# A change to a kernel

A Trainium2 kernel in raw Bass. Each change is traced through the code before it is run; then its result is given, and at the end why.

## The inputs

From the reference program:

~~~python
D_MODEL = 1024
BATCH = 1
SEQ = 1024
DEPTH = 2
GRID_W = 64
CTX_LEN = 256
Q_BLOCK = 128
ROPE_BASE = 10000.0
RMS_EPS = 1e-6
LN_EPS = 1e-5
MLA_HEADS = 8
MLA_Q_LORA = 384
MLA_KV_LORA = 256
MLA_NOPE = 64
MLA_ROPE = 32
MLA_V = 64
MLA_QK = MLA_NOPE + MLA_ROPE
MLA_SCALE = MLA_QK ** -0.5
HEAD_DIM = 64
GQA_HEADS = 8
GQA_KV_HEADS = 2
GQA_GROUP = GQA_HEADS // GQA_KV_HEADS
GQA_SCALE = HEAD_DIM ** -0.5
MIX_WIDTH = MLA_HEADS * MLA_V + GQA_HEADS * HEAD_DIM
IN_SPLITS = (MLA_Q_LORA,
             MLA_Q_LORA + MLA_KV_LORA,
             MLA_Q_LORA + MLA_KV_LORA + MLA_ROPE,
             MLA_Q_LORA + MLA_KV_LORA + MLA_ROPE + GQA_HEADS * HEAD_DIM,
             MLA_Q_LORA + MLA_KV_LORA + MLA_ROPE + (GQA_HEADS + GQA_KV_HEADS) * HEAD_DIM)
IN_COLS = MLA_Q_LORA + MLA_KV_LORA + MLA_ROPE + (GQA_HEADS + 2 * GQA_KV_HEADS) * HEAD_DIM
N_GROUPS = 4
EXPERTS_PER_GROUP = 8
N_EXPERTS = N_GROUPS * EXPERTS_PER_GROUP
TOP_K = 2
D_FF_EXPERT = 512
MOE_BLOCK = 128
def setup_inputs(seed: int = 0) -> dict:
    key = jax.random.key(seed)
    ks = jax.random.split(key, 26)
    f32 = jnp.float32
    L, D = DEPTH, D_MODEL
    def nrm(k, shape, scale):
        return jax.random.normal(k, shape, f32) * scale
    return {
        "x": nrm(ks[0], (BATCH, SEQ, D), 1.0),
        "c": nrm(ks[1], (BATCH, D), 1.0),
        "ctx": nrm(ks[2], (BATCH, CTX_LEN, D), 1.0),
        "c_ctx": nrm(ks[3], (D,), 1.0),
        "w_ada": nrm(ks[4], (L, D, 6 * D), D ** -0.5),
        "b_ada": nrm(ks[5], (L, 6 * D), 0.02),
        "w_in": nrm(ks[6], (L, D, IN_COLS), D ** -0.5),
        "g_q_a": 1.0 + nrm(ks[7], (L, MLA_Q_LORA), 0.02),
        "w_q_b": nrm(ks[8], (L, MLA_Q_LORA, MLA_HEADS * MLA_QK), MLA_Q_LORA ** -0.5),
        "g_kv_a": 1.0 + nrm(ks[9], (L, MLA_KV_LORA), 0.02),
        "w_kv_b": nrm(ks[10], (L, MLA_KV_LORA, MLA_HEADS * (MLA_NOPE + MLA_V)), MLA_KV_LORA ** -0.5),
        "g_gqa_q": 1.0 + nrm(ks[11], (L, HEAD_DIM), 0.02),
        "g_gqa_k": 1.0 + nrm(ks[12], (L, HEAD_DIM), 0.02),
        "w_o": nrm(ks[13], (L, MIX_WIDTH, D), MIX_WIDTH ** -0.5 * BETA),
        "ln1_g": 1.0 + nrm(ks[14], (L, D), 0.02),
        "ln1_b": nrm(ks[15], (L, D), 0.02),
        "w_router_grp": nrm(ks[16], (L, D, N_GROUPS), D ** -0.5),
        "b_router_grp": nrm(ks[17], (L, N_GROUPS), 0.01),
        "w_router_exp": nrm(ks[18], (L, D, N_EXPERTS), D ** -0.5),
        "b_router_exp": nrm(ks[19], (L, N_EXPERTS), 0.01),
        "w_gate": nrm(ks[20], (L, N_EXPERTS, D, D_FF_EXPERT), D ** -0.5),
        "w_up": nrm(ks[21], (L, N_EXPERTS, D, D_FF_EXPERT), D ** -0.5),
        "w_down": nrm(ks[22], (L, N_EXPERTS, D_FF_EXPERT, D), D_FF_EXPERT ** -0.5 * BETA),
        "ln2_g": 1.0 + nrm(ks[23], (L, D), 0.02),
        "ln2_b": nrm(ks[24], (L, D), 0.02),
    }
def setup_inputs(seed=0):
    import zlib
    import numpy as np
    out = dict(_drawn_inputs(seed))
    spreads = {}
    factors = {'ctx': 4.284,
     'g_q_a': 8.0,
     'g_kv_a': 8.0,
     'g_gqa_q': 8.0,
     'g_gqa_k': 8.0,
     'b_router_grp': 8.0,
     'b_router_exp': 6.266}
    for name, (base, spread) in spreads.items():
        noise = np.random.default_rng([zlib.crc32(name.encode()), seed]).standard_normal(out[name].shape)
        drawn = base * np.exp(spread * noise) if base else spread * noise
        out[name] = __import__('jax').numpy.asarray(drawn.astype(out[name].dtype))
    for name, factor in factors.items():
        out[name] = (out[name] * factor).astype(out[name].dtype)
    return out
~~~

## The kernel

This version passes the check below. Parts that the changes do not touch are left out, as marked.

~~~python
import numpy as np
import concourse.bass as bass
from concourse import mybir
from contextlib import ExitStack, contextmanager
F32 = mybir.dt.float32
I32 = mybir.dt.int32
F32R = mybir.dt.float32r
ALU = mybir.AluOpType
ACT = mybir.ActivationFunctionType
AX = mybir.AxisListType
P = 128
D = 1024
SEQ = 1024
CTX = 256
DEPTH = 2
KC = D // P
CT = CTX // P
LT = SEQ // P
NT = CT + LT
# ... lines 20 to 23 left out
H_MLA, QLORA, KVLORA, NOPE, ROPE, VD = 8, 384, 256, 64, 32, 64
QK = NOPE + ROPE
MLA_SCALE = QK ** -0.5
H_GQA, H_KV, HD = 8, 2, 64
GQA_SCALE = HD ** -0.5
HEADS = H_MLA + H_GQA
# ... lines 30 to 43 left out
        self.eng, self.sem, self.base, self.n = eng, sem, 0, 0
# ... lines 45 to 66 left out
        new_semaphore = cx.enter_context(semaphores(nc))
# ... lines 68 to 81 left out
        block = cx.enter_context(nc.Block())
# ... lines 83 to 98 left out
        def _(act):
            act.dma_start(ccol[:, 0, :], A["c_ctx"].rearrange("(p a) -> p a", a=KC)).then_inc(small, 16)
            act.dma_start(ccol[:, 1, :], A["c"][0].rearrange("(p a) -> p a", a=KC)).then_inc(small, 16)
            act.dma_start(brow[:, :], A["b_ada"].rearrange("l n -> (l n)").partition_broadcast(2)).then_inc(small, 16)
            act.dma_start(S["x_s"][0:CTX, :], A["ctx"][0]).then_inc(copied, 16)
            act.dma_start(S["x_s"][CTX:CTX + SEQ, :], A["x"][0]).then_inc(copied, 16)
            act.wait_ge(small, 49)
            nc.scalar.activation(scol[:, :, :].rearrange("p a s -> p s a"), ccol[:, :, :], ACT.Silu).then_inc(silu_done, 1)
            act.wait_ge(copied, 33)
# ... lines 108 to 123 left out
        def _(dve):
            dve.wait_ge(small, 49)
            for layer in range(DEPTH):
                with dve.Fori(0, per) as i:
                    for u in range(BUF):
                        dve.wait_ge(mm_done, (i + layer * per) * BUF + u + 2)
                        cols = bass.ds((i * BUF + u) * NW + layer * 6 * D, NW)
                        nc.vector.tensor_tensor(row[:, cols], ps[0:2, u, :], brow[:, cols], ALU.add).then_inc(evac, 1)
def projections(nc, A, S, C, layer):
    last_layer = layer == DEPTH - 1
    ZW = Z_ALL // 3
    with ExitStack() as cx:
        new_semaphore = cx.enter_context(semaphores(nc))
        def sb(name, shape, dt=F32):
            return cx.enter_context(nc.sbuf_tensor(f"{name}{layer}", shape, dt))
        def sem(name, start=1):
            return new_semaphore(f"{name}{layer}", start)
# ... lines 141 to 172 left out
        tp = [cx.enter_context(nc.psum_tensor(f"tp{b}_{layer}", [P, 4, P], F32)) for b in range(2)]
# ... lines 174 to 177 left out
        t_full, freed, hi_done = sem("t_full"), [sem("freed0"), sem("freed1")], sem("hi_done")
# ... lines 179 to 184 left out
        block = cx.enter_context(nc.Block())
# ... lines 186 to 245 left out
        def _(act):
# ... lines 247 to 269 left out
            def part_b1(t, g):
# ... lines 271 to 278 left out
                kv = up[:, 2, :].rearrange("p (h d) -> p h d", h=4)
# ... lines 280 to 312 left out
        def _(dve):
            ch = Chain(dve, dve_step)
            def turn(dst, src, heads, half, table, tile):
# ... lines 316 to 336 left out
            def part_b1(t, g):
# ... lines 338 to 345 left out
                kv = up[:, 0, :].rearrange("p (h d) -> p h d", h=4)
# ... lines 347 to 410 left out
        def _(pe):
            ident = C["ident"]
            def bank_free(b, n):
                pe.wait_ge(freed[b], n + 1)
            def part_x(t, taken):
                pe.wait_ge(x_loaded, 16 * (t + 1) + 1)
                for b in range(2):
# ... lines 418 to 420 left out
                    ins.then_inc(t_full, 1)
            def groups(jobs, taken, between=None):
                for n, job in enumerate(jobs):
# ... lines 424 to 427 left out
                    ins.then_inc(t_full, 1)
# ... lines 429 to 466 left out
            def part_heads(t, taken, between=None):
# ... lines 468 to 471 left out
                kk = gk2[:, :, :, :, :].bitcast(F32).rearrange("p a h b d -> p (a h b d)")
                groups([[(k_tok[:, h, :], QK) for h in range(4)], [(k_tok[:, h, :], QK) for h in range(4, 8)],
                           [(q_tok[:, h, :], QK) for h in range(4)], [(q_tok[:, h, :], QK) for h in range(4, 8)],
                           [(gg[:, bass.ts(j, P)], P) for j in range(4)], [(gg[:, bass.ts(j, P)], P) for j in range(4, 8)],
                           [(kk[:, bass.ts(j, P)], P) for j in range(2)], [(kk[:, bass.ts(j, P)], P) for j in range(2, 4)]], taken, between)
# ... lines 477 to 481 left out
            with pe.Fori(1, NT) as t:
                taken = 1 + 6 * (t - 1)
                part_x(t, taken)
                part_z(t, 0, taken)
                part_b1(t - 1, taken + 1)
                part_up(t - 1, taken + 1)
                part_z(t, 1)
                part_heads(t - 1, taken + 2, lambda k: part_z(t, 2, chunks=[k]))
            taken = 1 + 6 * (NT - 1)
# ... lines 491 to 723 stand in the diff
    dve.wait_ge(ch.sem, ch.base + ch.n + 1)
    nc.vector.memset(filler, 0.0)
    rstd = rs_wait(nc.vector.bn_aggr(mv[:, :], stats[:, :, :]))
    ch.link(nc.vector.tensor_scalar(u[:, :], u[:, :], mv[:, 0:1], rstd, ALU.subtract, ALU.mult))
    ch.link(nc.vector.tensor_tensor(u[:, :], u[:, :], gain, ALU.mult))
    return nc.vector.tensor_tensor(out, u[:, :], bias, ALU.add)
def pool_rstd(nc, pool, C, mv, veps, rstd, mv_ready, eps_done, rstd_ready, t):
    pool.wait_ge(mv_ready, t + 2)
    nc.gpsimd.tensor_tensor(veps[:, :], mv[:, 1:2], C["eps"][:, 15:16], ALU.add).then_inc(eps_done, 1)
    pool.wait_ge(eps_done, t + 2)
    nc.gpsimd.tensor_tensor(rstd[:, :], veps[:, :], C["mhalf"][:, 0:1], ALU.pow).then_inc(rstd_ready, 1)
def mix_and_route(nc, A, S, C, LG, layer, stream):
    first, end = (0, CT) if stream == 0 else (CT, NT)
    n_tiles = end - first
    NR = NGRP + NE
    name = f"{'ctx' if stream == 0 else 'lat'}{layer}"
    with ExitStack() as cx:
        new_semaphore = cx.enter_context(semaphores(nc))
        def sb(n, shape):
            return cx.enter_context(nc.sbuf_tensor(f"mr_{n}_{name}", shape, F32))
        def sem(n, start=1):
            return new_semaphore(f"mr_{n}_{name}", start)
# ... lines 746 to 749 left out
        ot = sb("ot", [P, KC, P])
# ... lines 751 to 761 left out
        tp = [cx.enter_context(nc.psum_tensor(f"mr_tp{b}_{name}", [P, 4, P], F32)) for b in range(2)]
        mp = cx.enter_context(nc.psum_tensor(f"mr_mp_{name}", [P, D], F32))
        rp = cx.enter_context(nc.psum_tensor(f"mr_rp_{name}", [P, 512], F32))
        w_loaded, v_loaded, o_loaded, x_loaded = sem("w_loaded"), sem("v_loaded", 0), sem("o_loaded"), sem("x_loaded")
        t_full, t_act, t_dve = sem("t_full"), sem("t_act"), sem("t_dve")
        o_taken = sem("o_taken")
        mix_full, r_full, steps = sem("mix_full"), sem("r_full"), sem("steps")
        mv_ready, eps_done, rstd_ready = sem("mv_ready"), sem("eps_done"), sem("rstd_ready")
        x1_ready, h_ready, out_stored = sem("x1_ready"), sem("h_ready"), sem("out_stored")
        block = cx.enter_context(nc.Block())
        STEPS = 9
# ... lines 773 to 775 left out
        def _(sp):
            def load(t):
                sp.dma_start(ot[:, :, :], S["o_s"][bass.ds(t + first, 1)].rearrange("a p c n -> p (a c) n")).then_inc(o_loaded, 16)
            load(0)
            sp.dma_start(w_o[:, :, :], A["w_o"][layer].rearrange("(a p) n -> p a n", p=P)).then_inc(w_loaded, 16)
            with sp.Fori(1, n_tiles) as t:
                sp.wait_ge(o_taken, t + 1)
                load(t)
        @block.gpsimd
        def _(pool):
            for n, part in enumerate((2, 3, 4)):
                c0 = layer * 6 * D + part * D
                pool.dma_start(bc[:, n, :], S["ada"][stream, c0:c0 + D].partition_broadcast(P)).then_inc(v_loaded, 16)
            pool.dma_start(bc[:, 3, :], A["ln1_g"][layer].partition_broadcast(P)).then_inc(v_loaded, 16)
            pool.dma_start(bc[:, 4, :], A["ln1_b"][layer].partition_broadcast(P)).then_inc(v_loaded, 16)
            pool.dma_start(w_r[:, :, 0:NGRP], A["w_router_grp"][layer].rearrange("(a p) n -> p a n", p=P)).then_inc(v_loaded, 16)
            pool.dma_start(w_r[:, :, NGRP:NR], A["w_router_exp"][layer].rearrange("(a p) n -> p a n", p=P)).then_inc(v_loaded, 16)
            pool.dma_start(b_r[:, 0:NGRP], A["b_router_grp"][layer].partition_broadcast(P)).then_inc(v_loaded, 16)
            pool.dma_start(b_r[:, NGRP:NR], A["b_router_exp"][layer].partition_broadcast(P)).then_inc(v_loaded, 16)
# ... lines 795 to 797 left out
        def _(act):
# ... lines 799 to 807 left out
            def store(t):
                act.wait_ge(x1_ready, t + 2)
                act.dma_start(row(S["x_s"], t), x1[:, :]).then_inc(out_stored, 16)
                act.wait_ge(h_ready, t + 2)
                act.dma_start(row(S["h_s"], t), h[:, :]).then_inc(out_stored, 16)
# ... lines 813 to 829 left out
                        ins = nc.tensor.transpose(tp[b][:, k, :], src[:, bass.ts(4 * b + k, P)], C["ident"][:, :])
# ... lines 831 to 897 left out
def routing(nc, S, C, R, layer):
    t0 = 0 if layer < DEPTH - 1 else CT
# ... lines 900 to 902 left out
    with ExitStack() as cx:
        new_semaphore = cx.enter_context(semaphores(nc))
        def sb(n, shape, dt=F32):
            return cx.enter_context(nc.sbuf_tensor(f"rt_{n}{layer}", shape, dt))
        def sem(n, start=1):
            return new_semaphore(f"rt_{n}{layer}", start)
# ... lines 909 to 937 left out
        block = cx.enter_context(nc.Block())
        LG = R["lg"][:, t0:NT, :]
        @block.sync
        def _(sp):
            for k, tile in T.items():
                sp.dma_start(tile[(slice(None),) * len(tile.shape)], C["dram"][k]).then_inc(tables, 16)
            sp.dma_start(h[:, :, :], S["h_s"][t0 * P:NT * P, :].rearrange("(t p) n -> p t n", p=P)).then_inc(h_loaded, 16)
        @block.scalar
        def _(act):
            act.wait_ge(shifted, 2)
            nc.scalar.activation(ex[:, :, :], ex[:, :, :], ACT.Exp).then_inc(exps, 1)
            act.wait_ge(shifted, 3)
            nc.scalar.activation(e2[:, :], e2[:, :], ACT.Exp).then_inc(exps, 1)
        @block.tensor
        def _(pe):
            pe.wait_ge(cnt_ready, 2)
            for j in range(nt):
                for i in range(j):
                    nc.tensor.matmul(pp[:, j * NE:(j + 1) * NE], C["ones"][:, :], cnt[:, i, :], start=(i == 0), stop=False)
                nc.tensor.matmul(pp[:, j * NE:(j + 1) * NE], C["tri"][:, :], cnt[:, j, :], start=(j == 0), stop=True)
            for i in range(nt):
                ins = nc.tensor.matmul(tt[:, 0:NE], C["ones"][:, :], cnt[:, i, :], start=(i == 0), stop=(i == nt - 1))
            ins.then_inc(prefix_done, 1)
# ... lines 961 to 1024 left out
        def _(pool):
            pool.wait_ge(h_loaded, 17)
            for k in range(TOPK):
                pool.wait_ge(idx_ready, k + 2)
                for t in range(nt):
                    pool.indirect_dma_start(S["xb"][:, :], bass.IndirectOffsetOnAxis(R["idx"][:, k, t:t + 1], 0),
                                            h[:, t, :], None, bounds_check=S["xb"].shape[0] - 1).then_inc(scattered, 16)
            pool.wait_ge(scattered, 16 * TOPK * nt)
def experts(nc, A, S, C, R, layer):
    nb = n_blocks(NT if layer < DEPTH - 1 else LT)
    turns = (nb + 1) // 2
    FC = FF // P
    with ExitStack() as cx:
        new_semaphore = cx.enter_context(semaphores(nc))
        def sb(n, shape):
            return cx.enter_context(nc.sbuf_tensor(f"ex_{n}{layer}", shape, F32))
        def sem(n, start=1):
            return new_semaphore(f"ex_{n}{layer}", start)
# ... lines 1043 to 1056 left out
        g_loaded, u_loaded, d_loaded = ([sem(f"{n}_loaded{u}") for u in range(2)] for n in "gud")
# ... lines 1058 to 1062 left out
        block = cx.enter_context(nc.Block())
# ... lines 1064 to 1081 left out
        def _(pool):
            n = filled(pool)
            rows = S["xb"].rearrange("(b p) n -> b p n", p=P)
# ... lines 1085 to 1107 left out
                        ins = nc.tensor.transpose(tx[k][:, c, :], xb[:, u, bass.ts(4 * k + c, P)], C["ident"][:, :])
# ... lines 1109 to 1131 left out
                            ins = nc.tensor.transpose(th[:, c, :], hm[:, bass.ts(c, P)], C["ident"][:, :])
# ... lines 1133 to 1181 left out
def combine(nc, A, S, C, R, layer, out):
    last = layer == DEPTH - 1
    t0 = CT if last else 0
    nt = NT - t0
    with ExitStack() as cx:
        new_semaphore = cx.enter_context(semaphores(nc))
        def sb(n, shape):
            return cx.enter_context(nc.sbuf_tensor(f"cb_{n}{layer}", shape, F32))
        def sem(n, start=1):
            return new_semaphore(f"cb_{n}{layer}", start)
# ... lines 1192 to 1204 left out
        block = cx.enter_context(nc.Block())
        STEPS = 7
        @block.gpsimd
        def _(pool):
            for t in range(nt):
                for k in range(TOPK):
                    pool.indirect_dma_start(y[k][:, t, :], None, S["xb"][:, :],
                                            bass.IndirectOffsetOnAxis(R["idx"][:, k, t:t + 1], 0),
                                            bounds_check=S["xb"].shape[0] - 1).then_inc(gathered[t], 16)
            for t in range(nt):
                pool_rstd(nc, pool, C, mv, veps, rstd, mv_ready, eps_done, rstd_ready, t)
        @block.sync
        def _(sp):
# ... lines 1218 to 1223 left out
            dst = (out[0] if last else S["x_s"]).rearrange("(t p) n -> t p n", p=P)
            with sp.Fori(0, nt) as t:
# ... lines 1226 to 1228 left out
                sp.dma_start(dst[bass.ds(t, 1)].rearrange("a p n -> p (a n)"), x2[:, :]).then_inc(out_stored, 16)
            sp.wait_ge(out_stored, 16 * nt + 1)
        @block.vector
        def _(dve):
            ch = Chain(dve, steps)
            dve.wait_ge(w_loaded, 65)
            for gate, first, n in ((0, 0, CT), (1, CT, LT)):
                if last and gate == 0:
                    continue
                done = 0 if last else first
                for i in range(n):
# ... lines 1240 to 1249 left out
                    nc.vector.scalar_tensor_tensor(u[:, :], xt[:, :], ALPHA, u[:, :], ALU.mult, ALU.add).then_inc(x_used, 1)
# ... lines 1251 to 1260 left out
def backbone(nc, A, consts, out, stop=None):
    S = {}
    def dram(name, shape):
        S[name] = nc.dram_tensor(name, shape, F32, kind="Internal").ap()
# ... lines 1265 to 1272 left out
    dram("v_s", [NT * P, (H_MLA + H_KV) * VD])
    dram("xb", [(NBP + 3) * P, D])
    with ExitStack() as cx:
        C = {k: cx.enter_context(nc.sbuf_tensor(f"c_{k}", list(consts[k].shape), F32)) for k in CONSTS}
        C["dram"] = consts
        C["xb_zeroed"] = cx.enter_context(nc.semaphore("xb_zeroed"))
        R = {"lg": cx.enter_context(nc.sbuf_tensor("logits", [P, NT, NGRP + NE], F32)),
             "wt": cx.enter_context(nc.sbuf_tensor("weights", [P, TOPK, NT], F32)),
             "idx": cx.enter_context(nc.sbuf_tensor("slots", [P, TOPK, NT], I32)),
             "blk": cx.enter_context(nc.sbuf_tensor("blocks", [P, NB + 3], I32))}
        loaded = cx.enter_context(nc.semaphore("consts_loaded"))
        with nc.Block() as block:
            @block.sync
            def _(sp):
                for k in CONSTS:
                    n = len(consts[k].shape)
                    at = (slice(None),) * n
                    sp.dma_start(C[k][at], consts[k]).then_inc(loaded, 16)
                sp.wait_ge(loaded, 16 * len(CONSTS))
        modulation(nc, A, S)
        if stop == "ada":
            return S
        for layer in range(DEPTH):
            with nc.sbuf_tensor(f"zeros{layer}", [P, D if layer == 0 else 8], F32) as zeros:
                C["zeros"] = zeros
# ... lines 1298 to 1314 stand in the diff
                mix_and_route(nc, A, S, C, R["lg"], layer, 0)
            mix_and_route(nc, A, S, C, R["lg"], layer, 1)
            if stop == "mix":
                return S
            routing(nc, S, C, R, layer)
            if stop == "route":
                return S
            experts(nc, A, S, C, R, layer)
# ... lines 1323 to 1326 left out
_INS = ["x", "c", "ctx", "c_ctx", "w_ada", "b_ada", "w_in", "g_q_a", "w_q_b", "g_kv_a", "w_kv_b", "g_gqa_q", "g_gqa_k",
        "w_o", "ln1_g", "ln1_b", "w_router_grp", "b_router_grp", "w_router_exp", "b_router_exp",
        "w_gate", "w_up", "w_down", "ln2_g", "ln2_b"]
def constants():
    f = np.float32
    i = np.arange(P)
    c = {"ident": np.eye(P, dtype=f), "tri": (i[:, None] < i[None, :]).astype(f), "ones": np.ones((P, P), f),
# ... lines 1334 to 1336 left out
    def all_rows(v):
        return np.ascontiguousarray(np.broadcast_to(np.asarray(v, f), (P,) + np.shape(v)))
# ... lines 1339 to 1345 left out
    for name, dim in (("rope_mla", ROPE), ("rope_gqa", HD)):
        half = dim // 2
# ... lines 1348 to 1374 left out
~~~

## The check

Each version is built for the chip and then run in the instruction-level simulator with its race detector on. The run must end, and the outputs must be finite and agree with the reference within bounds. A version can fail by a data race, a semaphore race, a deadlock, NaN or inf, wrong values, a read of memory that it has not written, or a refusal by the build. The simulator fills memory that was never written with NaN and refuses most reads of bytes that still belong to an earlier tile.

## Change 1, to the kernel above

~~~diff
--- before.py
+++ after.py
@@ -491,233 +491,359 @@
             part_b1(NT - 1, taken)
             part_up(NT - 1, taken)
             part_heads(NT - 1, taken + 1)
-def load_keys_values(nc, S, KV, sp):
-    for j in range(H_MLA // 2):
-        for n in range(2):
-            sp.dma_start(KV["k_mla"][n][:, 2 * j:2 * j + 2, :].bitcast(F32),
-                         S["k_mla"][n, :, 2 * j:2 * j + 2, :]).then_inc(KV["k_loaded"][j], 16)
-        if j == 0:
-            sp.dma_start(KV["v"][:, :, :], S["v_s"].rearrange("(t p) n -> p t n", p=P)).then_inc(KV["v_loaded"], 16)
-    sp.dma_start(KV["k_gqa"][:, :, :].bitcast(F32), S["k_gqa"]).then_inc(KV["k_loaded"][H_MLA // 2], 16)
-def attention(nc, S, C, KV, layer, tiles, kb, name):
-    first, last_tile = tiles
-    turns = (last_tile - first) // 2
-    UNITS, STEPS = HEADS // 2, 2 * HEADS
-    GRP = [(0, 4), (4, 7), (7, 10)] if kb == 10 else [(0, kb)]
-    assert GRP[-1][1] == kb
-    NG = len(GRP)
-    PIECES = [(a, min(a + 512, kb * P)) for a in range(0, kb * P, 512)]
-    SHARE = [range(kb * i // 4, kb * (i + 1) // 4) for i in range(4)]
+def attention(nc, S, C, layer):
+    G0 = H_MLA // 2
+    first_layer = layer < DEPTH - 1
+    U = []
+    for pair in range(HEADS // 2):
+        if first_layer:
+            U.append((pair, 0, CT, CT))
+        for half in range(2):
+            U.append((pair, CT + half * LT // 2, LT // 2, NT))
+    LATENT = [u for u in range(len(U)) if U[u][3] == NT]
+    AT = [sum(unit[3] for unit in U[:u]) for u in range(len(U) + 1)]
+    PT, QR = 6, 5
+    SC = [(0, 512), (512, 1024), (1024, 1280)]
+    def place(u):
+        return U[u] + (U[u][2] * P,)
+    def ahead(u, k):
+        if U[u][3] != NT:
+            return []
+        n = LATENT.index(u)
+        if k < 6 and n + 1 < len(LATENT):
+            return [(LATENT[n + 1], k + 2)] + ([(u + 1, k - 2)] if k >= 2 and U[u + 1][3] == CT else [])
+        if k >= 8 and n + 2 < len(LATENT):
+            return [(LATENT[n + 2], k - 8)]
+        return []
+    def turned(u, k):
+        if U[u][3] != NT:
+            return []
+        n = LATENT.index(u)
+        if k == 6 and n + 1 < len(LATENT):
+            return ([u + 1] if U[u + 1][3] == CT else []) + [LATENT[n + 1]]
+        return []
+    early = [0, 1] if first_layer else [0]
+    begun = [(v, s) for v in early for s in range(2 * U[v][2])] + [(LATENT[1], s) for s in range(2)]
+    T_BEFORE = {(v, s): early.index(v) for v in early for s in range(2 * U[v][2])}
+    T_BEFORE.update({(LATENT[1], s): len(early) for s in range(2)})
+    turns = list(early)
+    for u in range(len(U)):
+        for k in range(U[u][3]):
+            turns += turned(u, k)
+            begun += ahead(u, k)
+            T_BEFORE.update({vs: len(turns) for vs in ahead(u, k)})
+    A_NO = {vs: n for n, vs in enumerate(begun)}
+    T_NO = {v: n for n, v in enumerate(turns)}
+    assert len(A_NO) == len(begun) == sum(2 * unit[2] for unit in U) and len(T_NO) == len(U)
+    def rows_set(u):
+        return 16 * sum(2 * U[w][2] for w in range(u % QR, u + 1, QR))
+    def first_values(u):
+        return 4 if u and U[u - 1][3] != NT else 3
     with ExitStack() as cx:
         new_semaphore = cx.enter_context(semaphores(nc))
         def sb(n, shape, dt=F32):
-            return cx.enter_context(nc.sbuf_tensor(f"{n}_{name}{layer}", shape, dt))
-        def sem(n, start=1):
-            return new_semaphore(f"{n}_{name}{layer}", start)
-        qm = [sb(f"qm{n}", [QK, 2, H_MLA, P], F32R) for n in range(2)]
-        qg = sb("qg", [P, 2, H_GQA, P], F32R)
-        pr = sb("pr", [P, 2, kb * P])
-        pt = sb("pt", [P, 2, kb, 2, 2 * P])
-        nmax = sb("nmax", [P, 2])
-        rsum = sb("rsum", [P, 8])
-        rinv = sb("rinv", [P, 4])
-        diag = sb("diag", [P, 4, P])
-        ot = sb("ot", [P, 2, P])
-        sc = cx.enter_context(nc.psum_tensor(f"sc_{name}{layer}", [P, 2, 1536], F32))
-        tp = cx.enter_context(nc.psum_tensor(f"tp_{name}{layer}", [P, 4, P], F32))
-        op = cx.enter_context(nc.psum_tensor(f"op_{name}{layer}", [P, 2, 2 * P], F32))
-        qm_loaded, qg_loaded, o_stored, o_left = sem("qm_loaded"), sem("qg_loaded"), sem("o_stored", 0), sem("o_left")
-        s_full, max_done, exp_done = sem("s_full"), sem("max_done"), sem("exp_done")
-        t_full, t_dve, t_act = sem("t_full"), sem("t_dve"), sem("t_act")
-        inv_done, diag_done = sem("inv_done"), sem("diag_done")
-        v_done, r_full, r_out, o_out = sem("v_done"), sem("r_full"), sem("r_out"), sem("o_out")
-        rb = sb("rb", [P, 2 * P])
+            return cx.enter_context(nc.sbuf_tensor(f"at_{n}{layer}", shape, dt))
+        def sem(n):
+            return new_semaphore(f"at_{n}{layer}", 0)
+        km = sb("km", [P, 2, 2, 2, NT * P], F32R)
+        kg = sb("kg", [P, H_KV, NT * P], F32R)
+        kl = sb("kl", [P, H_KV, NT * P], F32R)
+        va = sb("va", [P, NT, (H_MLA + H_KV) * VD])
+        q = sb("q", [P, QR, 2, 4, 2, P], F32R)
+        pt = sb("pt", [P, PT, 2, 512])
+        acc = sb("acc", [P, 2, 2, 512])
+        raw = sb("raw", [P, 512])
+        ot = sb("ot", [P, 2, 4, P])
+        nm = sb("nm", [P, 3, 8])
+        nmT = sb("nmT", [8, 2, P], F32R)
+        rinv = sb("rinv", [P, 2, 8])
+        st = cx.enter_context(nc.psum_tensor(f"at_st{layer}", [P, 2, 2, 512], F32))
+        sc = cx.enter_context(nc.psum_tensor(f"at_sc{layer}", [P, 1536], F32))
+        op = cx.enter_context(nc.psum_tensor(f"at_op{layer}", [P, 512], F32))
+        k_loaded, g_loaded, v_loaded = [sem(f"k_loaded{s}") for s in range(2)], sem("g_loaded"), sem("v_loaded")
+        q_loaded, row_set = [sem(f"q_loaded{s}") for s in range(QR)], [sem(f"row_set{s}") for s in range(QR)]
+        ones_set, s_full, exp_done = sem("ones_set"), sem("s_full"), sem("exp_done")
+        a_full, max_done, nm_full, nm_out = sem("a_full"), sem("max_done"), sem("nm_full"), sem("nm_out")
+        v_done, acc_done, op_taken = sem("v_done"), sem("acc_done"), sem("op_taken")
+        r_full, inv_done, spread, ot_ready, o_stored = sem("r_full"), sem("inv_done"), sem("spread"), sem("ot_ready"), sem("o_stored")
         block = cx.enter_context(nc.Block())
-        N_DVE = min(NG, 2)
-        def place(n):
-            return n // 4, n % 4 // 2, n % 2
+        def sums_done(u):
+            return sum(unit[3] - 1 for unit in U[:u + 1])
         @block.sync
         def _(sp):
-            def q_rows(t, n):
-                return S["q_mla"][bass.ds(2 * t + first, 2), n].rearrange("a p h n -> p a h n")
-            def body(t):
-                if not isinstance(t, int):
-                    sp.wait_ge(s_full, STEPS * (t - 1) + 2 * H_MLA + 1)
-                for n in range(2):
-                    for a in range(2):
-                        sp.dma_start(qm[n][:, a].bitcast(F32), S["q_mla"][bass.ds(2 * t + (first + a), 1), n]
-                                     .rearrange("a p h n -> p (a h) n")).then_inc(qm_loaded, 16)
-                if not isinstance(t, int):
-                    sp.wait_ge(s_full, STEPS * t + 1)
-                for a in range(2):
-                    sp.dma_start(qg[:, a].bitcast(F32), S["q_gqa"][bass.ds(2 * t + (first + a), 1)]
-                                 .rearrange("a p h n -> p (a h) n")).then_inc(qg_loaded, 16)
-                if isinstance(t, int) and KV["fresh"]:
-                    load_keys_values(nc, S, KV, sp)
-            body(0)
-            if turns > 1:
-                with sp.Fori(1, turns) as t:
-                    body(t)
+            def load_q(u):
+                pair, t0, na, kb, nq = place(u)
+                s = u % QR
+                for x in range(2):
+                    if pair < G0:
+                        src = S["q_mla"][t0:t0 + na, x, :, 2 * pair:2 * pair + 2, :]
+                        dst = q[0:QK, s, x, 0:na]
+                    else:
+                        h = 2 * (pair - G0)
+                        rows = P if x == 0 else HD
+                        src = S["q_gqa"][t0:t0 + na, 0:rows, h:h + 2, :]
+                        dst = q[0:rows, s, x, 0:na]
+                    sp.dma_start(dst.rearrange("p a h n -> p a (h n)").bitcast(F32),
+                                 src.rearrange("a p h n -> p a (h n)")).then_inc(q_loaded[s], 16)
+            def load_k(pair):
+                for x in range(2):
+                    sp.dma_start(km[0:QK, pair % 2, x].bitcast(F32), S["k_mla"][x, :, 2 * pair:2 * pair + 2, :]).then_inc(k_loaded[pair % 2], 16)
+            def set_row(v):
+                pair, t0, na, kb, nq = place(v)
+                at, x = (QK, 0) if pair < G0 else (HD, 1)
+                sp.wait_ge(nm_out, T_NO[v] + 1)
+                for n in range(2 * na):
+                    sp.dma_start(q[at:at + 1, v % QR, x, n // 2, n % 2, :].bitcast(F32),
+                                 nmT[n:n + 1, T_NO[v] % 2, :].bitcast(F32)).then_inc(row_set[v % QR], 16)
+            def store(u):
+                pair, t0, na, kb, nq = place(u)
+                sp.wait_ge(ot_ready, u + 1)
+                sp.dma_start(S["o_s"][t0:t0 + na, :, pair, :].rearrange("a p n -> p a n"), ot[:, u % 2, 0:na, :]).then_inc(o_stored, 16)
+            load_q(0)
+            load_k(0)
+            load_q(1)
+            load_q(2)
+            sp.dma_start(va[:, :, :], S["v_s"].rearrange("(t p) n -> p t n", p=P)).then_inc(v_loaded, 16)
+            load_k(1)
+            load_q(3)
+            sp.dma_start(kg[:, :, :].bitcast(F32), S["k_gqa"][:, 0:H_KV, :]).then_inc(g_loaded, 16)
+            sp.dma_start(kl[0:HD, :, :].bitcast(F32), S["k_gqa"][0:HD, H_KV:2 * H_KV, :]).then_inc(g_loaded, 16)
+            for v in early:
+                set_row(v)
+            for u in range(len(U)):
+                pair = U[u][0]
+                if u > 0:
+                    sp.wait_ge(s_full, AT[u])
+                if u + 4 < len(U):
+                    load_q(u + 4)
+                if pair and U[u - 1][0] != pair and pair + 1 < G0:
+                    load_k(pair + 1)
+                if u > 0:
+                    store(u - 1)
+                for k in range(U[u][3]):
+                    for v in turned(u, k):
+                        set_row(v)
+            store(len(U) - 1)
+            sp.wait_ge(o_stored, 16 * len(U))
         @block.tensor
         def _(pe):
-            def scores(t, n, pieces):
-                unit, hh, a = place(n)
-                h = 2 * unit + hh
-                if pieces[0] == 0:
-                    if n % 4 == 0:
-                        if h < H_MLA:
-                            pe.wait_ge(KV["k_loaded"][unit], 33)
-                        if h == 0:
-                            pe.wait_ge(qm_loaded, 64 * (t + 1) + 1)
-                        if h == H_MLA:
-                            pe.wait_ge(KV["k_loaded"][H_MLA // 2], 17)
-                            pe.wait_ge(qg_loaded, 32 * (t + 1) + 1)
-                    pe.wait_ge(exp_done, STEPS * t + max(n - 1, 0) + 1)
-                if h < H_MLA:
-                    pairs = [(qm[x][:, a, h, :], KV["k_mla"][y][:, h, :]) for x, y in ((0, 0), (0, 1), (1, 0))]
+            def begin(v, s):
+                pair, t0, na, kb, nq = place(v)
+                a, h, n = s // 2, s % 2, A_NO[v, s]
+                if s == 0:
+                    pe.wait_ge(q_loaded[v % QR], 32 * (v // QR + 1))
+                    if pair < G0:
+                        pe.wait_ge(k_loaded[pair % 2], 32 * (pair // 2 + 1))
+                    else:
+                        pe.wait_ge(g_loaded, 32)
+                if n:
+                    pe.wait_ge(max_done, n)
+                if T_BEFORE[v, s]:
+                    pe.wait_ge(nm_out, T_BEFORE[v, s])
+                if pair < G0:
+                    qq, kk = q[0:QK, v % QR, 0, a, h, :], km[0:QK, pair % 2, 0, h, :]
                 else:
-                    g = h - H_MLA
-                    pairs = [(qg[:, a, g, :], KV["k_gqa"][:, x * H_KV + g // (H_GQA // H_KV), :]) for x in range(2)]
-                for p in pieces:
-                    lo, hi = PIECES[p]
-                    for m, (q, k) in enumerate(pairs):
-                        ins = nc.tensor.matmul(sc[:, n % 2, lo:hi], q, k[:, lo:hi], start=(m == 0), stop=(m == len(pairs) - 1))
-                if pieces[-1] == len(PIECES) - 1:
-                    ins.then_inc(s_full, 1)
-            def transposes(t, n, g):
-                if g == 0:
-                    pe.wait_ge(exp_done, STEPS * t + n + 2)
-                    pe.wait_ge(t_dve, N_DVE * (STEPS * t + n) + 1)
-                elif g == 1:
-                    pe.wait_ge(t_act, STEPS * t + n + 2)
-                else:
-                    pe.wait_ge(t_dve, N_DVE * (STEPS * t + n) + g)
-                lo, hi = GRP[g]
-                for k in range(lo, hi):
-                    ins = nc.tensor.transpose(tp[:, k - lo, :], pr[:, n % 2, k * P:(k + 1) * P], C["ident"][:, :])
-                ins.then_inc(t_full, 1)
-            def values(t, unit, blocks):
-                if 0 in blocks:
-                    if unit == 0:
-                        pe.wait_ge(KV["v_loaded"], 17)
-                    pe.wait_ge(t_dve, N_DVE * (STEPS * t + 4 * unit + 4) + 1)
-                    if NG == 3:
-                        pe.wait_ge(t_act, STEPS * t + 4 * unit + 5)
-                    pe.wait_ge(o_out, UNITS * t + unit + 1)
-                for k in blocks:
-                    for hh in range(2):
-                        h = 2 * unit + hh
-                        col = h if h < H_MLA else H_MLA + (h - H_MLA) // (H_GQA // H_KV)
-                        ins = nc.tensor.matmul(op[VD * hh:VD * hh + VD, 0, :], KV["v"][:, k, col * VD:(col + 1) * VD],
-                                               pt[:, unit % 2, k, hh, :], start=(k == 0), stop=(k == kb - 1))
-                if kb - 1 in blocks:
-                    ins.then_inc(v_done, 1)
-            def sums(t, unit):
-                pe.wait_ge(diag_done, UNITS * t + unit + 2)
-                for a in range(2):
-                    for hh in range(2):
-                        ins = nc.tensor.matmul(op[VD * hh:VD * hh + VD, 1, a * P:(a + 1) * P], C["ones"][:, 0:VD],
-                                               diag[:, 2 * hh + a, :], start=True, stop=True)
+                    qq, kk = q[0:HD, v % QR, 0, a, h, :], kg[0:HD, (pair - G0) // 2, :]
+                for lo, hi in SC:
+                    if lo < kb * P:
+                        hi = min(hi, kb * P)
+                        ins = nc.tensor.matmul(sc[:, lo:hi], qq, kk[:, lo:hi], start=True, stop=True)
+                ins.then_inc(a_full, 1)
+            def turn(v):
+                na = U[v][2]
+                pe.wait_ge(max_done, A_NO[v, 2 * na - 1] + 1)
+                if T_NO[v]:
+                    pe.wait_ge(nm_out, T_NO[v])
+                nc.tensor.transpose(sc[0:2 * na, 1280:1408], nm[:, v % 3, 0:2 * na], C["ident"][:, :]).then_inc(nm_full, 1)
+            def scores(u, k):
+                pair, t0, na, kb, nq = place(u)
+                s, j = u % QR, AT[u] + k
+                if k == 0:
+                    pe.wait_ge(row_set[s], rows_set(u))
+                if j >= 2:
+                    pe.wait_ge(exp_done, j - 1)
+                keys = slice(k * P, (k + 1) * P)
+                for h in range(2):
+                    if pair < G0:
+                        K = km[:, pair % 2, :, h, keys]
+                        passes = [(K[0:QK + 1, 0], q[0:QK + 1, s, 0, 0:na, h, :]), (K[0:QK, 0], q[0:QK, s, 1, 0:na, h, :]),
+                                  (K[0:QK, 1], q[0:QK, s, 0, 0:na, h, :])]
+                    else:
+                        kv = (pair - G0) // 2
+                        passes = [(kg[:, kv, keys], q[:, s, 0, 0:na, h, :]), (kl[0:HD + 1, kv, keys], q[0:HD + 1, s, 1, 0:na, h, :])]
+                    for m, (kk, qq) in enumerate(passes):
+                        ins = nc.tensor.matmul(st[:, j % 2, h, 0:nq], kk, qq, start=(m == 0), stop=(m == len(passes) - 1))
+                ins.then_inc(s_full, 1)
+            def values(u, k):
+                pair, t0, na, kb, nq = place(u)
+                j = AT[u] + k
+                if j == 0:
+                    pe.wait_ge(v_loaded, 16)
+                if k == 0 and u > 0:
+                    pe.wait_ge(ot_ready, u)
+                pe.wait_ge(exp_done, j + 1)
+                for h in range(2):
+                    col = 2 * pair + h if pair < G0 else H_MLA + (pair - G0) // 2
+                    ins = nc.tensor.matmul(op[VD * h:VD * h + VD, 0:nq], va[:, k, col * VD:(col + 1) * VD],
+                                           pt[:, j % PT, h, 0:nq], start=(k == 0), stop=(k == kb - 1))
+                ins.then_inc(v_done, 1)
+            def sums(u):
+                na = U[u][2]
+                pe.wait_ge(acc_done, sums_done(u))
+                pe.wait_ge(op_taken, u + 1)
+                for a in range(na):
+                    for h in range(2):
+                        ins = nc.tensor.matmul(op[:, 2 * (2 * a + h):2 * (2 * a + h) + 2], acc[:, u % 2, h, a * P:(a + 1) * P],
+                                               C["ones"][:, 0:2], start=True, stop=True)
                 ins.then_inc(r_full, 1)
-            with pe.Fori(0, turns) as t:
-                every = list(range(len(PIECES)))
-                scores(t, 0, every)
-                scores(t, 1, every)
-                for n in range(STEPS):
-                    for i in range(3):
-                        if i < NG:
-                            transposes(t, n, i)
-                        if n + 2 < STEPS and i < len(PIECES):
-                            scores(t, n + 2, [i])
-                    if n >= 4:
-                        if SHARE[n % 4]:
-                            values(t, n // 4 - 1, SHARE[n % 4])
-                        if n % 4 == 3:
-                            sums(t, n // 4 - 1)
-                values(t, UNITS - 1, range(kb))
-                sums(t, UNITS - 1)
+            def broadcast(u):
+                na = U[u][2]
+                pe.wait_ge(inv_done, u + 1)
+                for a in range(na):
+                    for h in range(2):
+                        ins = nc.tensor.matmul(op[VD * h:VD * h + VD, a * P:(a + 1) * P],
+                                               rinv[:, u % 2, 2 * a + h:2 * a + h + 1].to_broadcast([P, VD]),
+                                               C["ident"][:, :], start=True, stop=True)
+                ins.then_inc(spread, 1)
+            pe.wait_ge(ones_set, 3)
+            for v in early:
+                for s in range(2 * U[v][2]):
+                    begin(v, s)
+                turn(v)
+            for s in range(2):
+                begin(LATENT[1], s)
+            for u in range(len(U)):
+                kb = U[u][3]
+                f = first_values(u)
+                for k in range(kb):
+                    scores(u, k)
+                    for v in turned(u, k):
+                        turn(v)
+                    for v, s in ahead(u, k):
+                        begin(v, s)
+                    if k == 0 and u > 0 and f == 3:
+                        for i in range(U[u - 1][3] - (1 if first_values(u - 1) == 3 else 2), U[u - 1][3]):
+                            values(u - 1, i)
+                    if f == 4:
+                        if k == 0 and u > 1:
+                            broadcast(u - 2)
+                        if k == 1:
+                            for i in range(CT):
+                                values(u - 1, i)
+                        if k == 2:
+                            sums(u - 1)
+                        if k == 3:
+                            broadcast(u - 1)
+                    elif u > 0:
+                        if k == 1:
+                            sums(u - 1)
+                        if k == 2:
+                            broadcast(u - 1)
+                    if k == f:
+                        for i in range(f):
+                            values(u, i)
+                    if k > f and (k - f) % 2 == 0:
+                        values(u, k - 2)
+                        values(u, k - 1)
+            u = len(U) - 1
+            for i in range(U[u][3] - 1, U[u][3]):
+                values(u, i)
+            sums(u)
+            broadcast(u)
         @block.scalar
         def _(act):
-            def exponential(t, n):
-                act.wait_ge(max_done, STEPS * t + n + 2)
-                act.wait_ge(t_full, NG * (STEPS * t + max(n - 1, 0)) + 1)
-                act.wait_ge(inv_done, STEPS * t + max(n - 7, 0) + 1)
-                nc.scalar.activation(pr[:, n % 2, :], sc[:, n % 2, 0:kb * P], ACT.Exp, bias=nmax[:, n % 2:n % 2 + 1],
-                                     accum_out=rsum[:, n % 8:n % 8 + 1]).then_inc(exp_done, 1)
-            def spread(t, unit):
-                act.wait_ge(r_full, UNITS * t + unit + 2)
-                act.wait_ge(o_out, UNITS * t + unit + 1)
-                nc.scalar.activation(rb[:, :], op[:, 1, :], ACT.Copy).then_inc(r_out, 1)
-            with act.Fori(0, turns) as t:
-                exponential(t, 0)
-                for n in range(STEPS):
-                    if NG == 3:
-                        unit, hh, a = place(n)
-                        act.wait_ge(t_full, NG * (STEPS * t + n) + 2)
-                        act.wait_ge(v_done, UNITS * t + max(unit - 1, 0) + 1)
-                        lo, hi = GRP[0]
-                        nc.scalar.activation(pt[:, unit % 2, lo:hi, hh, a * P:(a + 1) * P], tp[:, 0:hi - lo, :],
-                                             ACT.Copy).then_inc(t_act, 1)
-                    if n + 1 < STEPS:
-                        exponential(t, n + 1)
-                    if n % 4 == 0 and n >= 8:
-                        spread(t, n // 4 - 2)
-                for unit in (UNITS - 2, UNITS - 1):
-                    spread(t, unit)
+            def exponential(u, k):
+                nq = U[u][2] * P
+                j = AT[u] + k
+                act.wait_ge(s_full, j + 1)
+                if j >= PT:
+                    act.wait_ge(v_done, j - PT + 1)
+                    w = max(i for i in range(len(U)) if AT[i] <= j - PT)
+                    act.wait_ge(acc_done, sums_done(w - 1) + max(j - PT - AT[w], 1))
+                nc.scalar.activation(pt[:, j % PT, :, 0:nq], st[:, j % 2, :, 0:nq], ACT.Exp).then_inc(exp_done, 1)
+            def take_values(u):
+                nq = U[u][2] * P
+                act.wait_ge(v_done, AT[u + 1])
+                if u > 0:
+                    act.wait_ge(ot_ready, u)
+                nc.scalar.activation(raw[:, 0:nq], op[:, 0:nq], ACT.Copy).then_inc(op_taken, 1)
+            def take_row(v):
+                na, n = U[v][2], T_NO[v]
+                act.wait_ge(nm_full, n + 1)
+                if n >= 2:
+                    w = turns[n - 2]
+                    act.wait_ge(row_set[w % QR], rows_set(w))
+                nc.scalar.activation(nmT[0:2 * na, n % 2, :], sc[0:2 * na, 1280:1408], ACT.Copy).then_inc(nm_out, 1)
+            ones = C["ones"][:, 0:1]
+            for s in range(2):
+                nc.scalar.activation(km[QK:QK + 1, s, 0].rearrange("p h n -> p (h n)"),
+                                     ones[QK:QK + 1, :].to_broadcast([1, 2 * NT * P]), ACT.Copy).then_inc(ones_set, 1)
+            nc.scalar.activation(kl[HD:HD + 1, :, :].rearrange("p h n -> p (h n)"),
+                                 ones[HD:HD + 1, :].to_broadcast([1, H_KV * NT * P]), ACT.Copy).then_inc(ones_set, 1)
+            for v in early:
+                take_row(v)
+            for u in range(len(U)):
+                f = first_values(u)
+                for k in range(U[u][3]):
+                    exponential(u, k)
+                    if k == 0 and u > 0 and f == 3:
+                        take_values(u - 1)
+                    if k == 1 and f == 4:
+                        take_values(u - 1)
+                    for v in turned(u, k):
+                        take_row(v)
+            take_values(len(U) - 1)
         @block.vector
         def _(dve):
-            def maximum(t, n):
-                dve.wait_ge(s_full, STEPS * t + n + 2)
-                dve.wait_ge(exp_done, STEPS * t + max(n - 1, 0) + 1)
-                nc.vector.tensor_reduce(nmax[:, n % 2:n % 2 + 1], sc[:, n % 2, 0:kb * P], AX.X, ALU.max,
-                                        negate=True).then_inc(max_done, 1)
-            def take(t, n, g):
-                unit, hh, a = place(n)
-                dve.wait_ge(t_full, NG * (STEPS * t + n) + g + 2)
-                dve.wait_ge(v_done, UNITS * t + max(unit - 1, 0) + 1)
-                lo, hi = GRP[g]
-                nc.vector.tensor_copy(pt[:, unit % 2, lo:hi, hh, a * P:(a + 1) * P], tp[:, 0:hi - lo, :]).then_inc(t_dve, 1)
-            def diagonals(t, unit):
-                dve.wait_ge(exp_done, STEPS * t + 4 * unit + 5)
-                for i in range(4):
-                    c = (4 * unit + i) % 8
-                    nc.vector.reciprocal(rinv[:, i:i + 1], rsum[:, c:c + 1]).then_inc(inv_done, 1)
-                dve.wait_ge(inv_done, STEPS * t + 4 * unit + 5)
-                dve.wait_ge(r_full, UNITS * t + unit + 1)
-                for i in range(4):
-                    ins = nc.vector.tensor_scalar(diag[:, i, :], C["ident"][:, :], rinv[:, i:i + 1], None, ALU.mult)
-                ins.then_inc(diag_done, 1)
-            def output(t, unit):
-                dve.wait_ge(v_done, UNITS * t + unit + 2)
-                dve.wait_ge(r_out, UNITS * t + unit + 2)
-                dve.wait_ge(o_left, UNITS * t + unit + 1)
-                nc.vector.tensor_tensor(ot[:, :, :], op[:, 0, :].rearrange("p (a n) -> p a n", a=2),
-                                        rb[:, :].rearrange("p (a n) -> p a n", a=2), ALU.mult).then_inc(o_out, 1)
-            with dve.Fori(0, turns) as t:
-                maximum(t, 0)
-                for n in range(STEPS):
-                    if n + 1 < STEPS:
-                        maximum(t, n + 1)
-                    take(t, n, 1 if NG == 3 else 0)
-                    if n % 4 == 0 and n >= 8:
-                        output(t, n // 4 - 2)
-                    if NG == 3:
-                        take(t, n, 2)
-                    if n % 4 == 2 and n >= 4:
-                        diagonals(t, n // 4 - 1)
-                output(t, UNITS - 2)
-                diagonals(t, UNITS - 1)
-                output(t, UNITS - 1)
-        @block.gpsimd
-        def _(pool):
-            with pool.Fori(0, turns) as t:
-                for unit in range(UNITS):
-                    pool.wait_ge(o_out, UNITS * t + unit + 2)
-                    for a in range(2):
-                        pool.dma_start(S["o_s"][bass.ds(2 * t + (first + a), 1), :, unit, :].rearrange("a p n -> p (a n)"),
-                                       ot[:, a, :]).then_inc(o_stored, 16)
-                    pool.wait_ge(o_stored, 32 * (UNITS * t + unit + 1))
-                    pool.sem_inc(o_left, 1)
+            def maximum(v, s):
+                kb = U[v][3]
+                dve.wait_ge(a_full, A_NO[v, s] + 1)
+                nc.vector.tensor_reduce(nm[:, v % 3, s:s + 1], sc[:, 0:kb * P], AX.X, ALU.max, negate=True).then_inc(max_done, 1)
+            def accumulate(u, k):
+                nq = U[u][2] * P
+                j = AT[u] + k
+                out = acc[:, u % 2, :, 0:nq]
+                dve.wait_ge(exp_done, j + 1)
+                if k == 1:
+                    if u >= 2:
+                        dve.wait_ge(r_full, u - 1)
+                    before = pt[:, (j - 1) % PT, :, 0:nq]
+                else:
+                    dve.wait_ge(acc_done, sums_done(u - 1) + k - 1)
+                    before = out
+                nc.vector.tensor_tensor(out, before, pt[:, j % PT, :, 0:nq], ALU.add).then_inc(acc_done, 1)
+            def invert(u):
+                na = U[u][2]
+                dve.wait_ge(r_full, u + 1)
+                nc.vector.reciprocal(rinv[:, u % 2, 0:2 * na], op[:, 0:4 * na].rearrange("p (s x) -> p s x", x=2)[:, :, 0]).then_inc(inv_done, 1)
+            def output(u):
+                nq = U[u][2] * P
+                dve.wait_ge(spread, u + 1)
+                if u >= 2:
+                    dve.wait_ge(o_stored, 16 * (u - 1))
+                nc.vector.tensor_tensor(ot[:, u % 2, 0:U[u][2], :].rearrange("p a n -> p (a n)"), raw[:, 0:nq], op[:, 0:nq],
+                                        ALU.mult).then_inc(ot_ready, 1)
+            for v, s in begun[:A_NO[LATENT[1], 1] + 1]:
+                maximum(v, s)
+            for u in range(len(U)):
+                f = first_values(u)
+                for k in range(U[u][3]):
+                    for v, s in ahead(u, k):
+                        maximum(v, s)
+                    if f == 4:
+                        if k == 0 and u > 1:
+                            output(u - 2)
+                        if k == 3:
+                            output(u - 1)
+                    elif u > 0 and k == 2:
+                        output(u - 1)
+                    if k > 0:
+                        accumulate(u, k)
+                    if u > 0 and k == (2 if f == 4 else 1):
+                        invert(u - 1)
+            u = len(U) - 1
+            invert(u)
+            output(u)
 def norm_steps(nc, dve, ch, u, stats, mv, rs_wait, gain, bias, out, filler):
     for n in range(2):
         ch.step(nc.vector.bn_stats(stats[:, n, :], u[:, n * 512:(n + 1) * 512]))
@@ -1298,17 +1424,7 @@
                 projections(nc, A, S, C, layer)
             if stop == "proj":
                 return S
-            with ExitStack() as kx:
-                new_semaphore = kx.enter_context(semaphores(nc))
-                KV = {"k_mla": [kx.enter_context(nc.sbuf_tensor(f"k_mla{n}_{layer}", [QK, H_MLA, NT * P], F32R)) for n in range(2)],
-                      "k_gqa": kx.enter_context(nc.sbuf_tensor(f"k_gqa{layer}", [P, 2 * H_KV, NT * P], F32R)),
-                      "v": kx.enter_context(nc.sbuf_tensor(f"v_all{layer}", [P, NT, (H_MLA + H_KV) * VD], F32)),
-                      "k_loaded": [new_semaphore(f"k_loaded{j}_{layer}") for j in range(H_MLA // 2 + 1)],
-                      "v_loaded": new_semaphore(f"v_loaded{layer}"), "fresh": True}
-                if layer < DEPTH - 1:
-                    attention(nc, S, C, KV, layer, (0, CT), CT, "ctx")
-                    KV["fresh"] = False
-                attention(nc, S, C, KV, layer, (CT, NT), NT, "lat")
+            attention(nc, S, C, layer)
             if stop == "attn":
                 return S
             if layer < DEPTH - 1:
~~~

### Trace

1. Hunks.
   - Hunk 1 removes `load_keys_values` and the two-tile `attention`, including its GpSimd store block with `o_left`.
   - It adds one `attention(nc, S, C, layer)` over a static unit list `U`. The SBUF tensors are `km`, `kg`, `kl`, `va`, `q` (5 slots), `pt` (6), `acc` (2), `raw`, `ot` (2), `nm` (3), `nmT` (2), `rinv` (2).
   - PSUM is `st`, `sc`, `op`. Every semaphore starts at 0. Stores move to the SP queue, counted by `o_stored`.
   - Hunk 2 replaces the `KV` setup and both calls with one call.

2. Space. In bytes per partition: `km` 40960, `kg` 10240, `kl` 10240, `va` 25600, `q` 40960, `pt` 24576, `acc` 8192, `raw` 2048, `ot` 4096, the small ones 1184. The sum is 168096. The removed buffers held over 200000, so SBUF shrinks. PSUM: `st` 4 banks, `sc` 3, `op` 1, which is exactly 8. Closed.

3. Unit list. Layer 0 gives per pair (0,2,2), (2,4,10), (6,4,10) as (t0, na, kb). Layer 1 gives the two latent units only. For latent `u`, `ahead` begins s=2..7 of the next latent at k=0..5, s=0,1 of the one after at k=8,9, and the four context strips at k=2..5. With `early` and the two initial strips, every strip occurs once.

4. Are all `values` issued?
   - f=3: k=3 gives 0..2, k=5 gives 3,4, k=7 gives 5,6, k=9 gives 7,8; item 9 follows at k=0 of the next unit.
   - f=4: 0..3, then 4,5 and 6,7, and `range(10-2, 10)` gives 8,9.
   - A context unit is served at k=1 of its successor. The last unit has f=3 and ends with item 9. Closed.

5. The `op` bank. For a latent successor with f=3: leftover values at k=0, `take_values` on ACT, `sums` at k=1 after `op_taken`, `invert` at k=1, `broadcast` at k=2 after `inv_done`, `output` at k=2, then `values(u,0)` after `ot_ready >= u`. With a context unit between, `broadcast(u-2)` and `output(u-2)` come at k=0, and `values(u-1,0)` at k=1 waits for `ot_ready >= u-1`, which that output supplies. PE, ACT and DVE never hold the bank together.

6. The `sc` banks. `begin` waits `max_done >= n`, so the previous strip is reduced. Transposes land in columns 1280:1408, bank 2, beside scores 1024:1280. Could a strip be written while ACT reads the row? `pe.wait_ge(nm_out, T_BEFORE[v, s])` closes that. `turn` waits for its last maximum; at k=6 the context unit's last strip is the newest in `A_NO`, so bank 2 has no reader. Closed.

7. The `st` and `pt` rings. Scores j wait `exp_done >= j-1`, so exponential j-2 has released the slot. Exponential j waits `v_done >= j-5` and `acc_done` up to the sum that reads item j-6; items 0 and 1 both need the first sum, hence `max(...,1)`. At u,k=6 item 0 is needed, and PE issued it at k=3 or 4. No cycle: PE at k=4 needs exponential k=3, which needs item AT-3, issued by the successor's k=0.

8. `q` and `km`. `load_q(u+4)` enters slot (u-1)%5 after `s_full >= AT[u]`, when unit u-1 is scored. `begin(u+3)` at k=8 finds its load issued one unit earlier. `load_k(pair+1)` follows the last score of pair-1. Each slot has its own semaphore: for v=5 in slot 0, `q_loaded[0] >= 64` is all that has been issued. `row_set` is also per slot, and its next fill is issued only after the unit is scored. Closed.

9. Bias row. `nmT[n]` goes to row 96 (MLA) or row 64 of x=1 (GQA), against ones written by ACT in `km` row 96 and `kl` row 64; `ones_set >= 3` precedes PE. Rounding the negative maximum shifts all keys of a query equally and cancels in the division. `nmT` reuse waits for `row_set` of `turns[n - 2]`. The start partitions 96 and 64 are quadrant starts. `kl` drops only the small lo·lo product. Closed.

10. `acc`, `rinv` and `raw`. `accumulate(u,1)` waits `r_full >= u-1`, so `sums(u-2)` has read that slot. Later sums wait on their predecessor's `acc_done`. `take_values(u)` waits `ot_ready >= u`. `rinv[u%2]` is rewritten after `output(u-2)`, which followed `spread`. Closed.

11. The stores. SP runs `sp.wait_ge(ot_ready, u + 1)` and then a DMA with `.then_inc(o_stored, 16)`. DVE runs, before overwriting `ot[:, u % 2]`, `dve.wait_ge(o_stored, 16 * (u - 1))`. Take u=2: the wait is for 16 and is meant for store 0. Is store 1 already in flight by then? `output(1)` needs no store wait since u<2, and SP issues store 1 as soon as `ot_ready` reaches 2. Output 2 comes a unit later. So store 0 and store 1 may both have been issued by then, with the wait at 16.

12. Does anything finish store 0 before store 1 is issued? SP between them waits on `nm_out`, `s_full` and `ot_ready`, and issues loads and rows; none depends on `o_stored`. `ot_ready` 2 follows `output(1)`, which has no store wait. For u=5 the wait is 64; `output(4)` waited only for 48, which covers store 2. So no wait on `o_stored` orders u-2 before u-1.

13. Does the queue close it? Both are on SP. The Trainium skill's page "DMA: Bandwidth & Descriptors" says completion is not FIFO per issuing engine, and that two DMAs in flight sharing one semaphore let a later one's early completions fill the count; it asks for one semaphore per in-flight slot. If nothing else orders the two stores, part of store u-1's increments can meet the wait meant for store u-2, whose `ot` slot is then rewritten. The removed code had its pool wait for all stores issued before `sem_inc(o_left, 1)`. The suspicion stands.

14. Remaining places. The final `sp.wait_ge(o_stored, 16 * len(U))` takes the full total and is sound. `g_loaded >= 32` and `v_loaded >= 16` are totals as well. SP order at a context unit: `store(u-1)` waits for an output made at k=0 of the next unit, whose rows were set earlier, so there is no deadlock.

15. Weighing. Arithmetic, banks, rings and space close. The one open doubt is `o_stored`, shared by successive stores with a wait below the issued total. It is first met at output 2 of layer 0. In elapsed time the older store would usually be finished, so values would likely be right; the doubt is whether the detector takes one queue's completions as ordered. The forecast is a semaphore race.

Verdict before the run: it fails with a semaphore race (chance of passing: 36 in 100).

### Result

The version passed the check. It also gave the right result on a Trainium2 chip.

## Why change 1 passed

A near version deadlocked:

~~~text
DeadlockException: Deadlock detected!
simulate(): machine quiescent with 36 timeline(s) still parked — deadlock:
  core 0 I-1412: parked on SemWait { wait: SyncWait { sync_type: semaphore, id: 122, ant_name: Some("at_nm_out0"), wait_mode: sem_ge_imm, wait_value: Some(4), wait_reg: None }, receive_overhead_ns: 0 }
  core 0 I-2040: parked on SemWait { wait: SyncWait { sync_type: semaphore, id: 122, ant_name: Some("at_nm_out0"), wait_mode: sem_ge_imm, wait_value: Some(4), wait_reg: None }, receive_overhead_ns: 29 }
[cut]
~~~

From that version to this one:

~~~diff
--- before.py
+++ after.py
@@ -525,9 +525,12 @@
     early = [0, 1] if first_layer else [0]
     begun = [(v, s) for v in early for s in range(2 * U[v][2])] + [(LATENT[1], s) for s in range(2)]
+    T_BEFORE = {(v, s): early.index(v) for v in early for s in range(2 * U[v][2])}
+    T_BEFORE.update({(LATENT[1], s): len(early) for s in range(2)})
     turns = list(early)
     for u in range(len(U)):
         for k in range(U[u][3]):
+            turns += turned(u, k)
             begun += ahead(u, k)
-            turns += turned(u, k)
+            T_BEFORE.update({vs: len(turns) for vs in ahead(u, k)})
     A_NO = {vs: n for n, vs in enumerate(begun)}
     T_NO = {v: n for n, v in enumerate(turns)}
@@ -636,7 +639,6 @@
                 if n:
                     pe.wait_ge(max_done, n)
-                done = sum(1 for t in T_NO if A_NO[t, 2 * U[t][2] - 1] < n)
-                if done:
-                    pe.wait_ge(nm_out, done)
+                if T_BEFORE[v, s]:
+                    pe.wait_ge(nm_out, T_BEFORE[v, s])
                 if pair < G0:
                     qq, kk = q[0:QK, v % QR, 0, a, h, :], km[0:QK, pair % 2, 0, h, :]
~~~

The riskiest place is PE's own wait on `nm_out`, because PE also issues the transposes that lead to it through ACT. The count must never include a `turn` that comes later in PE's program.

`T_BEFORE` holds `len(turns)`, recorded in PE's order, with `turns += turned(u, k)` before the strips of the same k. The wait `pe.wait_ge(nm_out, T_BEFORE[v, s])` therefore names only turns already issued.

The near version counted units whose last strip had a smaller `A_NO`. In layer 0, `LATENT` starts 1, 2, 4, 5 and unit 3 is a context unit. At u=2, k=5, `ahead` gives (4, 7) and then (3, 3). For (3, 3) the old count covers units 0, 1, 2 and also 4, whose last strip has just begun, so it is 4. Units 3 and 4 are turned only at k=6, so just three turns have been issued.

The message shows exactly `at_nm_out0` with `wait_value: Some(4)`. I-2040 is likely this PE wait. I-1412 is likely SP's `set_row` of unit 3, which also needs 4. `T_BEFORE` gives 3 for (3, 3).

The deciding rule comes from the code: an in-order engine cannot wait for a count that only its own later instruction leads to.

The trace in hindsight. Steps 11 to 13 and 15 turned the wait `dve.wait_ge(o_stored, 16 * (u - 1))` into a forecast, assuming that both stores can be outstanding together and that the detector reports their increments on one semaphore. The run shows it does not report this pair.

The arrangement is still in the passing version. The skill's DMA page warns that a later DMA's early completions can fill the count. In the printed code, store 0 can be issued once `output(0)` is made at u=1, k=3, and `output(2)` comes only at u=4, k=0, nearly two latent units later. The correct chip run alone does not settle whether the two stores are ordered.

Step 6 quoted `pe.wait_ge(nm_out, T_BEFORE[v, s])` only as protection of bank 2. It never compared the count with the turns PE had issued. Step 14 ruled out deadlock from SP's order alone. Walking u=2, k=5 and 6 would have given 3 turns issued and a wait for 3, closing the riskiest cycle. The space sum and the ring counts recount correctly.

To carry over. Where an engine waits on a count that its own later instructions feed through other engines, derive each waited value from that engine's issue order and walk the step where two units finish their strips together. Before reporting a DMA semaphore shared by two outstanding stores as a chip hazard, check whether the wait takes the issued total and whether other waits order the stores.
